# A change to a kernel

A Trainium2 kernel in Tile for eight cores. Each change is traced through the code before it is run; then its result is given, and at the end why.

## The inputs

From the reference program:

~~~python
D_MODEL = 1024
BATCH = 1
SEQ = 2048
DEPTH = 1
HEAD_DIM = 64
ATTN_WIDTH = 3 * D_MODEL // 4
N_ATTN_HEADS = ATTN_WIDTH // HEAD_DIM
CONV_WIDTH = D_MODEL - ATTN_WIDTH
MIX_WIDTH = ATTN_WIDTH + CONV_WIDTH
IN_WIDTH = 4 * ATTN_WIDTH + 4 * CONV_WIDTH
CONV_K = 3
DILATED_PATTERNS = ((128, 1), (512, 4), (2048, 16))
BLOCK = 128
ROPE_THETA = 10000.0
NORM_EPS = 1e-6
kernel_name = "hybrid_dilated_attn_shortconv_layer"
_drawn_inputs = setup_float32
def setup_float32(seed: int = 0) -> dict:
    key = jax.random.key(0)
    ks = jax.random.split(key, 6)
    x = jax.random.normal(ks[0], (BATCH, SEQ, D_MODEL), jnp.float32)
    norm_pre_g = 1.0 + 0.01 * jax.random.normal(ks[1], (D_MODEL,), jnp.float32)
    w_in = jax.random.normal(ks[2], (D_MODEL, IN_WIDTH), jnp.float32) * D_MODEL ** -0.5
    conv_w = jax.random.normal(ks[3], (CONV_K, CONV_WIDTH), jnp.float32) * CONV_K ** -0.5
    w_out = jax.random.normal(ks[4], (MIX_WIDTH, D_MODEL), jnp.float32) * MIX_WIDTH ** -0.5
    norm_post_g = 1.0 + 0.01 * jax.random.normal(ks[5], (D_MODEL,), jnp.float32)
    return {"x": x, "norm_pre_g": norm_pre_g, "w_in": w_in, "conv_w": conv_w,
            "w_out": w_out, "norm_post_g": norm_post_g}
def setup_float32(seed=0):
    import zlib
    import numpy as np
    out = dict(_drawn_inputs(seed))
    spreads = {}
    factors = {'norm_pre_g': 3.561, 'norm_post_g': 7.66}
    for name, (base, spread) in spreads.items():
        noise = np.random.default_rng([zlib.crc32(name.encode()), seed]).standard_normal(out[name].shape)
        drawn = base * np.exp(spread * noise) if base else spread * noise
        out[name] = __import__('jax').numpy.asarray(drawn.astype(out[name].dtype))
    for name, factor in factors.items():
        out[name] = (out[name] * factor).astype(out[name].dtype)
    return out
def setup_inputs():
    return {k: jnp.asarray(v).astype(jnp.bfloat16) for k, v in setup_float32(0).items()}
~~~

## The kernel

This version passes the check below.

~~~python
import numpy as np
import ml_dtypes
from concourse import mybir
import concourse.bass as bass
BF = mybir.dt.bfloat16
F32 = mybir.dt.float32
ACTF = mybir.ActivationFunctionType
ALU = mybir.AluOpType
NPBF = ml_dtypes.bfloat16
SHIFT = 24.0
LO, HI = float(NPBF(np.exp(-70.0))), float(NPBF(np.exp(70.0)))
def input_shard_spec():
    return {}
def _consts():
    pos = np.arange(2048, dtype=np.float64)
    inv = 10000.0 ** (-np.arange(32, dtype=np.float64) * 2.0 / 64)
    ang = inv[:, None] * pos[None, :]
    cos = np.tile(np.cos(ang), (4, 1))
    s = np.sin(ang)
    sin = np.concatenate([-s, s, -s, s], 0)
    cs = np.stack([cos, sin], 1).astype(NPBF)
    perm = np.zeros((128, 128))
    for p in range(128):
        perm[p ^ 32, p] = 1.0
    ident = np.eye(128)
    sq = np.stack([ident, perm], 1).astype(NPBF)
    k = np.arange(128)[:, None]
    mb = np.zeros((2, 128, 192))
    for par in range(2):
        a, i = np.divmod(np.arange(64), 32)
        q = 64 * a + 32 * par + i
        R, c = np.divmod(np.arange(64), 8)
        j4 = 16 * R + 8 * par + c
        R, c = np.divmod(np.arange(16), 2)
        j16 = 4 * R + 2 * par + c
        mb[par, :, 0:64] = k <= q[None]
        mb[par, :, 64:128] = k <= j4[None]
        for t in range(4):
            mb[par, :, 128 + 16 * t:144 + 16 * t] = k <= 32 * t + j16[None]
    mbp = np.zeros((2, 128, 128))
    for par in range(2):
        a, i = np.divmod(np.arange(64), 32)
        q = 64 * a + 32 * par + i
        R, c = np.divmod(np.arange(64), 8)
        j4 = 16 * R + 8 * par + c
        mbp[par, :, 0:64] = k >= q[None]
        mbp[par, :, 64:128] = k >= j4[None]
    qa = np.arange(128)[None]
    ma = np.broadcast_to(np.concatenate([k <= qa, k >= qa], 1)[None], (2, 128, 256))
    maskb = np.concatenate([mb, mbp, ma], 2).astype(NPBF)
    sel = np.zeros((8, 14, 128))
    for i in range(6):
        sel[i, i, 0:64] = 0.5
        if i >= 4:
            sel[i + 2, i, 64:128] = 0.5
    for i in range(4):
        for p in range(2):
            sel[2 * i + p, 6 + 2 * i + p, 64:128] = 0.5
    pair = (np.arange(128)[:, None] % 64 == np.arange(128)[None] % 64).astype(np.float32)
    hm = np.ones((8, 8), np.float32)
    hm[0, 0:2] = 0.0
    return cs, sq, maskb, sel.astype(NPBF), pair, hm
def _exact_consts():
    ang = np.arange(2048, dtype=np.float64)[:, None] * (10000.0 ** (-np.arange(32, dtype=np.float64) * 2.0 / 64))[None]
    c, s = np.cos(ang), np.sin(ang)
    rp = np.concatenate([c, c, -s, s], 1).astype(np.float32)
    qi = np.arange(128)[:, None]
    kj = np.arange(256)[None]
    ok = (qi + 128 - kj >= 0) & (qi + 128 - kj <= 128)
    mk = np.stack([ok, ok & (kj >= 128)], 0)
    return rp, np.where(mk, 0.0, -1e30).astype(np.float32), np.eye(128).astype(NPBF)
def exact_path(tc, ins, out):
    nc = tc.nc
    x = ins["x"][0]
    rp_d, mk_d, id_d = [nc.inline_tensor(a, name=f"ecst{i}") for i, a in enumerate(_exact_consts())]
    qkv = nc.dram_tensor("e_qkv", [2048, 2304], BF)
    gz = nc.dram_tensor("e_gz", [2048, 1280], F32)
    uz = nc.dram_tensor("e_uz", [2050, 256], F32)
    num = nc.dram_tensor("e_num", [3, 2048, 768], F32)
    md = nc.dram_tensor("e_md", [3, 2048, 24], F32)
    with tc.sbuf_pool(name="ec", bufs=1) as ec:
        idn = ec.tile([128, 128], BF, name="e_idn")
        nc.sync.dma_start(out=idn[:], in_=id_d[:, :])
        g8 = ec.tile([128, 1024], BF, name="e_g")
        nc.sync.dma_start(out=g8[:], in_=ins["norm_pre_g"].rearrange("(o d) -> o d", o=1).broadcast_to([128, 1024]))
        gp = ec.tile([128, 1024], BF, name="e_gp")
        nc.sync.dma_start(out=gp[:], in_=ins["norm_post_g"].rearrange("(o d) -> o d", o=1).broadcast_to([128, 1024]))
        cw = ec.tile([128, 3, 256], BF, name="e_cw")
        for j in range(3):
            nc.sync.dma_start(out=cw[:, j, :], in_=ins["conv_w"][j:j + 1, :].broadcast_to([128, 256]))
        mh = ec.tile([128, 1], F32, name="e_mh")
        nc.vector.memset(mh[:], -0.5)
        zr = ec.tile([2, 256], F32, name="e_zr")
        nc.vector.memset(zr[:], 0.0)
        nc.sync.dma_start(out=uz[0:2, :], in_=zr[:])
        def rms(wkp, xt):
            sq = wkp.tile([128, 1024], F32, name="e_sq")
            ss = wkp.tile([128, 1], F32, name="e_ss")
            nc.scalar.activation(sq[:], xt, ACTF.Square, accum_out=ss[:])
            nc.vector.tensor_scalar(ss[:], ss[:], 1.0 / 1024, 1e-6, op0=ALU.mult, op1=ALU.add)
            nc.gpsimd.tensor_tensor(ss[:], ss[:], mh[:], op=ALU.pow)
            return ss
        def silu(wkp, z, n, name):
            th = wkp.tile([128, n], F32, name=name)
            nc.scalar.activation(th[:], z, ACTF.Tanh, scale=0.5)
            nc.vector.tensor_scalar(th[:], th[:], 0.5, 0.5, op0=ALU.mult, op1=ALU.add)
            nc.vector.tensor_tensor(th[:], th[:], z, op=ALU.mult)
            return th
        with tc.sbuf_pool(name="e1", bufs=1) as e1, tc.psum_pool(name="ep1", bufs=2) as ep:
            wi = e1.tile([128, 8, 4096], BF, name="e_wi")
            nc.sync.dma_start(out=wi[:], in_=ins["w_in"].rearrange("(k p) e -> p k e", p=128))
            with tc.For_i(0, 16, 1) as i:
                r0 = i * 128
                xt = e1.tile([128, 1024], BF, name="e_x")
                nc.sync.dma_start(out=xt[:], in_=x[bass.ds(r0, 128), :])
                rp = e1.tile([128, 4, 32], F32, name="e_rp")
                nc.sync.dma_start(out=rp[:], in_=rp_d[bass.ds(r0, 128), :].rearrange("p (a f) -> p a f", a=4))
                rs = rms(e1, xt[:])
                h = e1.tile([128, 1024], BF, name="e_h")
                nc.vector.scalar_tensor_tensor(h[:], xt[:], rs[:], g8[:], op0=ALU.mult, op1=ALU.mult)
                hT = e1.tile([128, 8, 128], BF, name="e_hT")
                for k in range(8):
                    tp = ep.tile([128, 128], BF, name="e_tp")
                    nc.tensor.transpose(tp[:], h[:, 128 * k:128 * k + 128], idn[:])
                    nc.vector.tensor_copy(hT[:, k, :], tp[:])
                z = e1.tile([128, 4096], F32, name="e_z")
                for e in range(8):
                    ps = ep.tile([128, 512], F32, name="e_ps")
                    for k in range(8):
                        nc.tensor.matmul(ps[:], hT[:, k, :], wi[:, k, 512 * e:512 * e + 512], start=(k == 0), stop=(k == 7))
                    nc.scalar.activation(z[:, 512 * e:512 * e + 512], ps[:], ACTF.Copy)
                ro = e1.tile([128, 2304], BF, name="e_ro")
                zv = z[:, 0:1536].rearrange("p (h a f) -> p h a f", a=2, f=32)
                t1 = e1.tile([128, 24, 2, 32], F32, name="e_t1")
                t2 = e1.tile([128, 24, 2, 32], F32, name="e_t2")
                nc.vector.tensor_tensor(t1[:], zv, rp[:, 0:2, :].unsqueeze(1).to_broadcast([128, 24, 2, 32]), op=ALU.mult)
                for a in range(2):
                    nc.vector.tensor_tensor(t2[:, :, a, :], zv[:, :, 1 - a, :], rp[:, 2 + a, :].unsqueeze(1).to_broadcast([128, 24, 32]), op=ALU.mult)
                nc.vector.tensor_tensor(ro[:, 0:1536], t1[:].rearrange("p h a f -> p (h a f)"), t2[:].rearrange("p h a f -> p (h a f)"), op=ALU.add)
                nc.scalar.activation(ro[:, 1536:2304], z[:, 1536:2304], ACTF.Copy)
                nc.sync.dma_start(out=qkv[bass.ds(r0, 128), :], in_=ro[:])
                go = e1.tile([128, 1280], F32, name="e_go")
                nc.vector.tensor_copy(go[:, 0:768], silu(e1, z[:, 2304:3072], 768, "e_s1")[:])
                nc.vector.tensor_tensor(go[:, 768:1024], silu(e1, z[:, 3840:4096], 256, "e_s2")[:], z[:, 3328:3584], op=ALU.mult)
                nc.vector.memset(go[:, 1024:1280], 0.0)
                nc.sync.dma_start(out=gz[bass.ds(r0, 128), :], in_=go[:])
                u = e1.tile([128, 256], F32, name="e_u")
                nc.vector.tensor_tensor(u[:], z[:, 3072:3328], z[:, 3584:3840], op=ALU.mult)
                nc.sync.dma_start(out=uz[bass.ds(r0 + 2, 128), :], in_=u[:])
        for pi, d in enumerate((1, 4, 16)):
            with tc.sbuf_pool(name=f"e2_{d}", bufs=1) as e2, tc.psum_pool(name=f"ep2_{d}", bufs=2) as ep:
                nb = 16 // d
                with tc.For_i(0, 16, 1) as u:
                    res = u // nb
                    blk = u % nb
                    fst = (nb - blk) // nb
                    def rows(t, s, c0, c1):
                        return t[bass.ds(s, 128, d), c0:c1]
                    mk = e2.tile([128, 256], F32, name="e_mk")
                    nc.sync.dma_start(out=mk[:], in_=mk_d[bass.ds(fst, 1), :, :].rearrange("o p f -> p (o f)"))
                    cur = nc.s_assert_within(blk * (128 * d) + res, 0, 2047 - 127 * d, skip_runtime_bounds_check_because="blk < 16 // d and res < d")
                    prv = nc.s_assert_within((blk - 1 + fst) * (128 * d) + res, 0, 2047 - 127 * d, skip_runtime_bounds_check_because="the first block is its own predecessor")
                    qc = e2.tile([128, 2304], BF, name="e_qc")
                    nc.sync.dma_start(out=qc[:], in_=rows(qkv, cur, 0, 2304))
                    kp = e2.tile([128, 1536], BF, name="e_kp")
                    nc.sync.dma_start(out=kp[:], in_=rows(qkv, prv, 768, 2304))
                    nm = e2.tile([128, 768], F32, name="e_nm")
                    mo = e2.tile([128, 24], F32, name="e_mo")
                    for h2 in range(6):
                        tp = ep.tile([128, 3, 128], BF, name="e_tq")
                        for j, src in enumerate((qc[:, 128 * h2:128 * h2 + 128], kp[:, 128 * h2:128 * h2 + 128], qc[:, 768 + 128 * h2:896 + 128 * h2])):
                            nc.tensor.transpose(tp[:, j, :], src, idn[:])
                        qk = e2.tile([128, 3, 128], BF, name="e_qk")
                        nc.vector.tensor_copy(qk[:], tp[:])
                        for hh in range(2):
                            hd = 2 * h2 + hh
                            pr = slice(64 * hh, 64 * hh + 64)
                            sp_ = ep.tile([128, 256], F32, name="e_sp")
                            nc.tensor.matmul(sp_[:], qk[pr, 0, :], qk[pr, 1:3, :].rearrange("p a k -> p (a k)"), start=True, stop=True)
                            s = e2.tile([128, 256], F32, name="e_s")
                            nc.vector.scalar_tensor_tensor(s[:], sp_[:], 0.125, mk[:], op0=ALU.mult, op1=ALU.add)
                            nc.vector.reduce_max(mo[:, hd:hd + 1], s[:], axis=mybir.AxisListType.X)
                            ng = e2.tile([128, 1], F32, name="e_ng")
                            nc.vector.tensor_scalar(ng[:], mo[:, hd:hd + 1], -1.0, None, op0=ALU.mult)
                            p = e2.tile([128, 256], BF, name="e_p")
                            nc.scalar.activation(p[:], s[:], ACTF.Exp, bias=ng[:], accum_out=mo[:, 12 + hd:13 + hd])
                            pt = ep.tile([128, 2, 128], BF, name="e_pt")
                            for j in range(2):
                                nc.tensor.transpose(pt[:, j, :], p[:, 128 * j:128 * j + 128], idn[:])
                            pT = e2.tile([128, 2, 128], BF, name="e_pT")
                            nc.vector.tensor_copy(pT[:], pt[:])
                            op_ = ep.tile([128, 64], F32, name="e_op")
                            nc.tensor.matmul(op_[:], pT[:, 0, :], kp[:, 768 + 64 * hd:832 + 64 * hd], start=True, stop=False)
                            nc.tensor.matmul(op_[:], pT[:, 1, :], qc[:, 1536 + 64 * hd:1600 + 64 * hd], start=False, stop=True)
                            nc.vector.tensor_copy(nm[:, 64 * hd:64 * hd + 64], op_[:])
                    nc.sync.dma_start(out=rows(num[pi], cur, 0, 768), in_=nm[:])
                    nc.sync.dma_start(out=rows(md[pi], cur, 0, 24), in_=mo[:])
        with tc.sbuf_pool(name="e3", bufs=1) as e3, tc.psum_pool(name="ep3", bufs=2) as ep:
            wo = e3.tile([128, 8, 1024], BF, name="e_wo")
            nc.sync.dma_start(out=wo[:], in_=ins["w_out"].rearrange("(k p) d -> p k d", p=128))
            with tc.For_i(0, 16, 1) as i:
                r0 = i * 128
                nm = e3.tile([128, 3, 768], F32, name="e_nm3")
                mo = e3.tile([128, 3, 24], F32, name="e_mo3")
                for pi in range(3):
                    nc.sync.dma_start(out=nm[:, pi, :], in_=num[pi, bass.ds(r0, 128), :])
                    nc.sync.dma_start(out=mo[:, pi, :], in_=md[pi, bass.ds(r0, 128), :])
                go = e3.tile([128, 1280], F32, name="e_go3")
                nc.sync.dma_start(out=go[:], in_=gz[bass.ds(r0, 128), :])
                us = e3.tile([128, 3, 256], F32, name="e_us")
                for j in range(3):
                    nc.sync.dma_start(out=us[:, j, :], in_=uz[bass.ds(r0 + j, 128), :])
                xt = e3.tile([128, 1024], BF, name="e_x3")
                nc.sync.dma_start(out=xt[:], in_=x[bass.ds(r0, 128), :])
                mx = e3.tile([128, 12], F32, name="e_mx")
                nc.vector.tensor_tensor(mx[:], mo[:, 0, 0:12], mo[:, 1, 0:12], op=ALU.max)
                nc.vector.tensor_tensor(mx[:], mx[:], mo[:, 2, 0:12], op=ALU.max)
                w = e3.tile([128, 3, 12], F32, name="e_w")
                D = e3.tile([128, 12], F32, name="e_D")
                t = e3.tile([128, 12], F32, name="e_t")
                for pi in range(3):
                    nc.vector.tensor_tensor(w[:, pi, :], mo[:, pi, 0:12], mx[:], op=ALU.subtract)
                    nc.scalar.activation(w[:, pi, :], w[:, pi, :], ACTF.Exp)
                    if pi == 0:
                        nc.vector.tensor_tensor(D[:], w[:, 0, :], mo[:, 0, 12:24], op=ALU.mult)
                    else:
                        nc.vector.tensor_tensor(t[:], w[:, pi, :], mo[:, pi, 12:24], op=ALU.mult)
                        nc.vector.tensor_tensor(D[:], D[:], t[:], op=ALU.add)
                nc.vector.reciprocal(D[:], D[:])
                o = e3.tile([128, 12, 64], F32, name="e_o")
                for pi in range(3):
                    nc.vector.tensor_tensor(w[:, pi, :], w[:, pi, :], D[:], op=ALU.mult)
                    nv = nm[:, pi, :].rearrange("p (h e) -> p h e", h=12)
                    nc.vector.tensor_tensor(nv, nv, w[:, pi, :].unsqueeze(2).to_broadcast([128, 12, 64]), op=ALU.mult)
                    if pi == 1:
                        nc.vector.tensor_tensor(o[:], nm[:, 0, :].rearrange("p (h e) -> p h e", h=12), nv, op=ALU.add)
                    if pi == 2:
                        nc.vector.tensor_tensor(o[:], o[:], nv, op=ALU.add)
                mix = e3.tile([128, 1024], BF, name="e_mix")
                nc.vector.tensor_tensor(mix[:, 0:768], o[:].rearrange("p h e -> p (h e)"), go[:, 0:768], op=ALU.mult)
                for j in range(3):
                    nc.vector.tensor_tensor(us[:, j, :], us[:, j, :], cw[:, j, :], op=ALU.mult)
                    if j:
                        nc.vector.tensor_tensor(us[:, 0, :], us[:, 0, :], us[:, j, :], op=ALU.add)
                nc.vector.tensor_tensor(mix[:, 768:1024], us[:, 0, :], go[:, 768:1024], op=ALU.mult)
                mT = e3.tile([128, 8, 128], BF, name="e_mT")
                for k in range(8):
                    tp = ep.tile([128, 128], BF, name="e_tp3")
                    nc.tensor.transpose(tp[:], mix[:, 128 * k:128 * k + 128], idn[:])
                    nc.vector.tensor_copy(mT[:, k, :], tp[:])
                y = e3.tile([128, 1024], F32, name="e_y")
                for hf in range(2):
                    ps = ep.tile([128, 512], F32, name="e_ps3")
                    for k in range(8):
                        nc.tensor.matmul(ps[:], mT[:, k, :], wo[:, k, 512 * hf:512 * hf + 512], start=(k == 0), stop=(k == 7))
                    nc.scalar.activation(y[:, 512 * hf:512 * hf + 512], ps[:], ACTF.Copy)
                rs = rms(e3, y[:])
                nc.vector.scalar_tensor_tensor(y[:], y[:], rs[:], gp[:], op0=ALU.mult, op1=ALU.mult)
                ot = e3.tile([128, 1024], BF, name="e_ot")
                nc.vector.tensor_tensor(ot[:], y[:], xt[:], op=ALU.add)
                nc.sync.dma_start(out=out[bass.ds(r0, 128), :], in_=ot[:])
def kernel(tc, ins, outs):
    nc = tc.nc
    out = outs[0][0]
    with tc.sbuf_pool(name="fl", bufs=1) as fl:
        bsum = fl.tile([1, 1], F32, name="bsum")
        bint = fl.tile([1, 1], mybir.dt.int32, name="bint")
        main_path(tc, ins, out, bsum, bint)
        bad = nc.values_load(bint[:], min_val=0, max_val=1)
        with tc.If(bad != 0):
            exact_path(tc, ins, out)
def main_path(tc, ins, out, bsum, bint):
    nc = tc.nc
    x = ins["x"][0]
    w_in, w_out, conv_w = ins["w_in"], ins["w_out"], ins["conv_w"]
    cs_d, sq_d, mb_d, sel_d, pair_d, hm_d = [
        nc.inline_tensor(a, name=f"cst{i}") for i, a in enumerate(_consts())
    ]
    pid = nc.sync.partition_id()
    pidg = nc.gpsimd.partition_id()
    pidv = nc.vector.partition_id()
    parv = (pidv % 2) * 32
    with (
        tc.sbuf_pool(name="sb", bufs=1) as sb,
        tc.sbuf_pool(name="wk", bufs=2) as wk,
        tc.sbuf_pool(name="pp", bufs=4) as pp,
        tc.sbuf_pool(name="w1", bufs=1) as w1,
        tc.psum_pool(name="pm", bufs=2) as pm,
        tc.psum_pool(name="pst", bufs=4) as pst,
        tc.psum_pool(name="po", bufs=1) as po,
    ):
        xo = sb.tile([128, 2, 1024], BF, name="xo")
        for a in range(2):
            nc.sync.dma_start(
                out=xo[:, a, :],
                in_=x.rearrange("(t n) d -> t n d", t=4)[2 * a:2 * a + 2, bass.ds(pid * 64, 64), :])
        xh = sb.tile([8, 1024], BF, name="xh")
        hm = sb.tile([8, 1], F32, name="hm")
        cs = sb.tile([128, 2, 2048], BF, name="cs")
        sq = sb.tile([128, 2, 128], BF, name="sq")
        nc.scalar.dma_start(out=sq[:], in_=sq_d[:, :, :])
        ident = sq[:, 0, :]
        perm = sq[:, 1, :]
        g8 = sb.tile([14, 128], BF, name="g8")
        nc.scalar.dma_start(out=g8[0:8, :], in_=ins["norm_pre_g"].rearrange("(k p) -> k p", k=8))
        nc.scalar.dma_start(out=g8[8:14, :], in_=conv_w.rearrange("j (a p) -> (j a) p", p=128))
        wgc = sb.tile([128, 8, 1792], BF, name="wgc")
        wgc_src = w_in[:, 2304:4096].rearrange("(k p) e -> p k e", p=128)
        for a, b in ((0, 384),):
            nc.sync.dma_start(out=wgc[:, :, a:b], in_=wgc_src[:, :, a:b])
        wqkv = sb.tile([128, 3, 8, 128], BF, name="wqkv")
        offa = nc.s_assert_within(pid * 128 - ((pid + 2) // 8) * 192, 0, 704, skip_runtime_bounds_check_because="pid is in range(8)")
        offb = (pid // 2) * 128 + 64
        offag = nc.s_assert_within(pidg * 128 - ((pidg + 2) // 8) * 192, 0, 704, skip_runtime_bounds_check_because="pid is in range(8)")
        for o_ in (offa, offb):
            c_ = 0 if o_ is offa else 64
            nc.sync.dma_start(out=wqkv[:, 1, :, c_:c_ + 64],
                              in_=w_in[:, bass.ds(o_ + 768, 64)].rearrange("(k p) e -> p k e", p=128))
        nc.sync.dma_start(out=cs[:, :, 0:512], in_=cs_d[:, :, 0:512])
        nc.sync.dma_start(out=xh[0:2, :], in_=x[bass.ds((pid * 64 + 2046) % 2048, 2), :])
        nc.sync.dma_start(out=xh[2:8, :], in_=x[510:2046, :].rearrange("(t n) d -> t n d", n=512)[:, bass.ds(pid * 64, 2), :])
        nc.sync.dma_start(out=hm[:], in_=hm_d[bass.ds(pid, 1), :].rearrange("o p -> p o"))
        mh = sb.tile([128, 1], F32, name="mh")
        nc.vector.memset(mh[:], -0.5)
        nsh = sb.tile([128, 1], F32, name="nsh")
        nc.vector.memset(nsh[:], -SHIFT)
        one8 = sb.tile([8, 1], F32, name="one8")
        nc.vector.memset(one8[:], 1.0)
        V1 = sb.tile([128, 16, 192], BF, name="V1")
        V4 = sb.tile([128, 16, 192], BF, name="V4")
        V16 = sb.tile([128, 16, 192], BF, name="V16")
        nc.gpsimd.memset(V1[:, :, 64:128], 1.0)
        ho = sb.tile([128, 2, 1024], BF, name="ho")
        wu = sb.tile([128, 512], BF, name="wu")
        nc.vector.memset(wu[:], 0.0)
        for i in range(10):
            wps = pst.tile([128, 512], F32, name="s")
            nc.tensor.matmul(wps[:], wu[:, 0:128], wu[:], start=True, stop=True)
        ssq = [sb.tile([128, 1], F32, name=f"ss{a}") for a in range(2)]
        rr = [sb.tile([128, 1], F32, name=f"rr{a}") for a in range(2)]
        for a in range(2):
            nc.scalar.activation(ho[:, a, :], xo[:, a, :], ACTF.Square, accum_out=ssq[a][:])
            nc.vector.tensor_scalar(rr[a][:], ssq[a][:], 1.0 / 1024, 1e-6, op0=ALU.mult, op1=ALU.add)
            nc.gpsimd.tensor_tensor(rr[a][:], rr[a][:], mh[:], op=ALU.pow)
            nc.vector.tensor_scalar(ho[:, a, :], xo[:, a, :], rr[a][:], None, op0=ALU.mult)
        gps = pst.tile([128, 14], BF, name="s")
        nc.tensor.transpose(gps[:], g8[:], ident[0:14, 0:14])
        gT = sb.tile([128, 8], F32, name="gT")
        nc.vector.tensor_copy(gT[:], gps[:, 0:8])
        cwT = sb.tile([128, 6], F32, name="cwT")
        nc.vector.tensor_scalar(cwT[:], gps[:, 8:14], 0.5, None, op0=ALU.mult)
        hT = sb.tile([128, 8, 4, 66], BF, name="hT")
        for a in range(2):
            for k4 in range(2):
                tp = pst.tile([128, 4, 128], BF, name="s")
                for kk in range(4):
                    k = 4 * k4 + kk
                    nc.tensor.transpose(tp[:, kk, :], ho[:, a, 128 * k:128 * k + 128], ident)
                for kk in range(4):
                    k = 4 * k4 + kk
                    o_ = hT[:, k, 2 * a:2 * a + 2, 2:66]
                    i_ = tp[:, kk, :].rearrange("p (t i) -> p t i", t=2)
                    if k4 == 0:
                        nc.vector.tensor_scalar(o_, i_, gT[:, k:k + 1], None, op0=ALU.mult)
                    else:
                        nc.scalar.activation(o_, i_, ACTF.Copy, scale=gT[:, k:k + 1])
        ev = [sb.tile([128, 8, 512], BF, name=f"ev{t}") for t in range(4)]
        rc = [sb.tile([128, 8, 64], BF, name=f"rc{t}") for t in range(4)]
        dn = [sb.tile([8, 96], BF, name=f"dn{t}") for t in range(4)]
        bad8 = sb.tile([1, 8, 4], BF, name="bad8")
        badc = sb.tile([8, 4], F32, name="badc")
        with tc.collective(replica_groups=[list(range(8))],
                           shared_outs=[e[:] for e in ev + rc + dn + [bad8]], sems=14) as cc:
            mb = sb.tile([128, 576], BF, name="mb")
            sel = sb.tile([8, 14, 128], BF, name="sel")
            pair = sb.tile([128, 128], F32, name="pair")
            wo = sb.tile([128, 8, 1024], BF, name="wo")
            gp = sb.tile([128, 512], BF, name="gp")
            xr = sb.tile([128, 4, 512], BF, name="xr")
            def gather(t):
                n = cc.remote_dma_broadcast_einops(ev[t][:], hT[:, :, t, 2:66], remote_sem=cc.sems[t],
                                                   repeat="R p k f -> S p k (R f)")
                cc.wait_inc(cc.sems[t], n, acquire=[ev[t][:]])
            def load_qv(m):
                nc.gpsimd.dma_start(out=wqkv[:, m, :, 0:64],
                                    in_=w_in[:, bass.ds(offag + 768 * m, 64)].rearrange("(k p) e -> p k e", p=128))
                nc.gpsimd.dma_start(out=wqkv[:, m, :, 64:128],
                                    in_=w_in[:, bass.ds((pidg // 2) * 128 + 64 + 768 * m, 64)].rearrange("(k p) e -> p k e", p=128))
            def load_rope(eng, h):
                eng.dma_start(out=cs[:, :, 512 * h:512 * h + 512], in_=cs_d[:, :, 512 * h:512 * h + 512])
            def load_w(eng, a, b):
                eng.dma_start(out=wgc[:, :, a:b], in_=wgc_src[:, :, a:b])
            def load_wo(a):
                nc.sync.dma_start(out=wo[:, a:a + 4, :], in_=w_out.rearrange("(k p) d -> p k d", p=128)[:, a:a + 4, :])
            def load_out():
                nc.sync.dma_start(out=pair[:], in_=pair_d[:, :])
                for h in range(2):
                    nc.sync.dma_start(out=gp[64 * h:64 * h + 64, :], in_=ins["norm_post_g"][512 * h:512 * h + 512].rearrange("(o d) -> o d", o=1).broadcast_to([64, 512]))
                    nc.sync.dma_start(out=xr[64 * h:64 * h + 64, :, :],
                                      in_=x.rearrange("(t n) d -> n t d", t=4)[bass.ds(pid * 64, 64), :, 512 * h:512 * h + 512])
            ssh = sb.tile([8, 1], F32, name="ssh")
            hh = sb.tile([8, 1024], BF, name="hh")
            rh = sb.tile([8, 1], F32, name="rh")
            def halo():
                nc.scalar.activation(hh[:], xh[:], ACTF.Square, accum_out=ssh[:])
                nc.vector.tensor_scalar(rh[:], ssh[:], 1.0 / 1024, 1e-6, op0=ALU.mult, op1=ALU.add)
                nc.gpsimd.tensor_tensor(rh[:], rh[:], mh[0:8, :], op=ALU.pow)
                nc.vector.tensor_scalar(hh[:], xh[:], rh[:], hm[:], op0=ALU.mult, op1=ALU.mult)
            def halo_t():
                tph = pst.tile([128, 8, 8], BF, name="s")
                for k in range(8):
                    nc.tensor.transpose(tph[:, k, :], hh[:, 128 * k:128 * k + 128], ident[0:8, 0:8])
                nc.vector.tensor_tensor(hT[:, :, :, 0:2], tph[:].rearrange("p k (t i) -> p k t i", t=4),
                                        gT[:].unsqueeze(2).unsqueeze(3).to_broadcast([128, 8, 4, 2]), op=ALU.mult)
            sg = sb.tile([128, 6, 256], BF, name="sg")
            hTo = hT[:, :, :, 2:66]
            def silu2(dst, ps):
                th = w1.tile([128, 256], F32, name="th")
                nc.scalar.activation(th[:], ps, ACTF.Tanh, scale=0.5)
                nc.vector.scalar_tensor_tensor(dst, th[:], 1.0, ps, op0=ALU.add, op1=ALU.mult)
            def gate(i):
                ps = pst.tile([128, 512], F32, name="s")
                for k in range(8):
                    nc.tensor.matmul(ps[:, 0:256], wgc[:, k, 128 * i:128 * i + 128], hTo[:, k], start=(k == 0), stop=(k == 7))
                silu2(sg[:, i, :], ps[:, 0:256])
            cv = sb.tile([128, 2, 256], BF, name="cv")
            def conv(a):
                def proj(c, halo):
                    ps = pm.tile([128, 512], F32, name="mm")
                    n = 264 if halo else 256
                    for k in range(8):
                        nc.tensor.matmul(ps[:, 0:n], wgc[:, k, 768 + 256 * c + 128 * a:768 + 256 * c + 128 * a + 128],
                                         hT[:, k] if halo else hTo[:, k], start=(k == 0), stop=(k == 7))
                    return ps[:, 0:n]
                ch = proj(0, True)
                chs = w1.tile([128, 264], F32, name="chs")
                nc.scalar.activation(chs[:], ch, ACTF.Copy)
                yield
                c_c = proj(2, True)
                u = w1.tile([128, 4, 66], F32, name="u")
                nc.vector.tensor_tensor(u[:].rearrange("p t i -> p (t i)"), chs[:], c_c, op=ALU.mult)
                y = w1.tile([128, 4, 64], F32, name="y")
                nc.vector.tensor_scalar(y[:], u[:, :, 0:64], cwT[:, a:a + 1], None, op0=ALU.mult)
                for j in (1, 2):
                    nc.vector.scalar_tensor_tensor(y[:], u[:, :, j:j + 64], cwT[:, 2 * j + a:2 * j + a + 1], y[:], op0=ALU.mult, op1=ALU.add)
                yield
                cb = proj(1, False)
                y2 = w1.tile([128, 256], F32, name="y2")
                nc.vector.tensor_tensor(y2[:], y[:].rearrange("p t i -> p (t i)"), cb, op=ALU.mult)
                yield
                gc = proj(3, False)
                sgc = w1.tile([128, 256], F32, name="sgc")
                silu2(sgc[:], gc)
                nc.vector.tensor_tensor(cv[:, a, :], y2[:], sgc[:], op=ALU.mult)
                yield
            K = sb.tile([128, 2048], BF, name="K")
            Qs = [sb.tile([128, 512], BF, name=f"Q{t}") for t in range(4)]
            def proj_pieces(t):
                def pr(m):
                    ps = pm.tile([128, 512], F32, name="mm")
                    for k in range(8):
                        nc.tensor.matmul(ps[:], wqkv[:, m, k, :], ev[t][:, k, :], start=(k == 0), stop=(k == 7))
                    z = wk.tile([128, 512], BF, name="z")
                    nc.scalar.activation(z[:], ps[:], ACTF.Copy)
                    t1 = wk.tile([128, 512], BF, name="t1")
                    nc.vector.tensor_tensor(t1[:], z[:], cs[:, 0, 512 * t:512 * t + 512], op=ALU.mult)
                    return z, t1
                def rot(z, t1):
                    pr_ = pm.tile([128, 512], F32, name="mm")
                    nc.tensor.matmul(pr_[:], perm, z[:], start=True, stop=True)
                    t2 = wk.tile([128, 512], BF, name="t2")
                    nc.vector.tensor_tensor(t2[:], pr_[:], cs[:, 1, 512 * t:512 * t + 512], op=ALU.mult)
                    return t1, t2
                zk = pr(1)
                yield
                pv = pm.tile([128, 512], F32, name="mm")
                def vv(j):
                    for k in range(8):
                        nc.tensor.matmul(pv[:, 128 * j:128 * j + 128], ev[t][:, k, 128 * j:128 * j + 128], wqkv[:, 2, k, :],
                                         start=(k == 0), stop=(k == 7))
                vv(0)
                vv(1)
                yield
                vv(2)
                vv(3)
                v1v = V1[:, 4 * t:4 * t + 4, :].rearrange("p b (c e) -> p b c e", c=3)[:, :, 0::2, :]
                nc.vector.tensor_copy(v1v, pv[:].rearrange("p (b c e) -> p b c e", b=4, c=2))
                for j in range(4):
                    src = V1[:, 4 * t + j, :]
                    d4 = V4[32 * j:32 * j + 32, 4 * t:4 * t + 4, :]
                    d16 = V16[32 * t + 8 * j:32 * t + 8 * j + 8, :, :]
                    nc.sync.dma_start(out=d4, in_=src)
                    nc.sync.dma_start(out=d16, in_=src)
                t1, t2 = rot(*zk)
                nc.vector.tensor_tensor(K[:, 512 * t:512 * t + 512], t1[:], t2[:], op=ALU.add)
                yield
                zq = pr(0)
                yield
                t1, t2 = rot(*zq)
                Q = Qs[t]
                nc.vector.tensor_tensor(Q[0:64, :], t1[0:64, :], t2[0:64, :], op=ALU.add)
                nc.vector.tensor_tensor(
                    Q[64:128, 0:256].rearrange("p (r i) -> p r i", r=8),
                    t1[64:128, :].rearrange("p (r i) -> p r i", r=8)[:, :, bass.ds(parv, 32)],
                    t2[64:128, :].rearrange("p (r i) -> p r i", r=8)[:, :, bass.ds(parv, 32)], op=ALU.add)
                yield
            def attn_pieces(t):
                Q = Qs[t]
                oA = po.tile([128, 512], F32, name="oA")
                oB = po.tile([128, 256], F32, name="oB")
                first = [True, True]
                QA, QB, KA, KB = Q[0:64, :], Q[64:128, :], K[0:64, :], K[64:128, :]
                def scores(blocks, nA, m, aoff, moff):
                    n, nB = len(blocks), nA // 2
                    sA = pst.tile([128, 512], F32, name="s")
                    sB = pst.tile([128, 256], F32, name="s")
                    for i, (ks, vt, qa, qb) in enumerate(blocks):
                        nc.tensor.matmul(sA[0:m, nA * i:nA * i + nA], KA[:, ks], QA[:, qa], start=True, stop=True)
                        nc.tensor.matmul(sB[0:m, nB * i:nB * (i + 1)], KB[:, ks], QB[:, qb], start=True, stop=True)
                    pA = pp.tile([128, 512], BF, name="pA")
                    pB = pp.tile([128, 256], BF, name="pB")
                    nc.scalar.activation(pA[0:m, 0:nA * n], sA[0:m, 0:nA * n], ACTF.Exp, scale=0.125, bias=nsh[0:m, :])
                    a = pA[0:m, 0:n * nA].rearrange("p (b q) -> p b q", b=n)
                    nc.vector.tensor_tensor(a, a, mb[0:m, 320 + aoff:320 + aoff + nA].unsqueeze(1).to_broadcast([m, n, nA]), op=ALU.mult)
                    nc.scalar.activation(pB[0:m, 0:nB * n], sB[0:m, 0:nB * n], ACTF.Exp, scale=0.125, bias=nsh[0:m, :])
                    b = pB[0:m, 0:n * nB].rearrange("p (b q) -> p b q", b=n)
                    nc.vector.tensor_tensor(b, b, mb[0:m, moff:moff + nB].unsqueeze(1).to_broadcast([m, n, nB]), op=ALU.mult)
                    return pA, pB
                def pvs(p, blocks, nA, m):
                    pA, pB = p
                    for i, (ks, vt, qa, qb) in enumerate(blocks):
                        nc.tensor.matmul(oA[:, qa], vt[0:m, 0:128], pA[0:m, nA * i:nA * i + nA], start=first[0], stop=False, skip_group_check=True)
                        first[0] = False
                    for i, (ks, vt, qa, qb) in enumerate(blocks):
                        nc.tensor.matmul(oB[:, qb], vt[0:m, 64:192], pB[0:m, nA // 2 * i:nA // 2 * (i + 1)], start=first[1], stop=False, skip_group_check=True)
                        first[1] = False
                S_ = slice
                c0 = 4 * t
                def d1(bs, d):
                    return [(S_(128 * (b - d), 128 * (b - d) + 128), V1[:, b - d, :], S_(128 * (b - c0), 128 * (b - c0) + 128), S_(64 * (b - c0), 64 * (b - c0) + 64)) for b in bs]
                def d4(tk):
                    return [(S_(512 * tk + r, 512 * tk + 512, 4), V4[:, 4 * tk + r, :], S_(r, 512, 4), S_(r, 256, 4)) for r in range(4)]
                jobs = [(d1(range(c0, c0 + 4), 0), 128, 128, 0, 0),
                        (d1(range(max(c0, 1), c0 + 4), 1), 128, 128, 128, 192)]
                if t:
                    jobs.append((d4(t - 1), 128, 128, 128, 256))
                jobs.append((d4(t), 128, 128, 0, 64))
                jobs.append(([(S_(r, 512 * (t + 1), 16), V16[:, r, :], S_(r, 512, 16), S_(r, 256, 16)) for r in range(16)], 32, 32 * (t + 1), 32 * t, 128 + 16 * t))
                ps = {}
                for i in range(len(jobs) + 2):
                    if i < len(jobs):
                        ps[i] = scores(*jobs[i])
                        yield
                    if i >= 2:
                        pvs(ps.pop(i - 2), *jobs[i - 2][:3])
                        yield
                tA = wk.tile([128, 512], BF, name="tA")
                tB = wk.tile([128, 256], BF, name="tB")
                nc.vector.tensor_copy(tA[:], oA[:])
                nc.scalar.activation(tB[:], oB[:], ACTF.Copy)
                s_ = cc.sems[4 + t]
                n = cc.remote_dma_broadcast_einops(rc[t][0:64], tA[0:64, :], remote_sem=s_, rearrange="R p (S f) -> S p R f")
                n += cc.remote_dma_broadcast_einops(dn[t][:, 0:64], tA[64:65, :], remote_sem=s_, rearrange="R p (S f) -> S (R p) f")
                n += cc.remote_dma_broadcast_einops(rc[t][64:128, 0:4, :].rearrange("p a (b f) -> p (a b) f", b=2), tB[64:128, :], remote_sem=s_, rearrange="R p (S f) -> S p R f")
                n += cc.remote_dma_broadcast_einops(dn[t][:, 64:96], tB[0:1, :], remote_sem=s_, rearrange="R p (S f) -> S (R p) f")
                cc.wait_inc(s_, n, acquire=[rc[t][:], dn[t][:]])
                yield
            def out_pieces(t):
                cl = wk.tile([8, 96], BF, name="cl")
                nc.vector.tensor_scalar(cl[:], dn[t][:], LO, HI, op0=ALU.max, op1=ALU.min)
                rdb = wk.tile([8, 96], BF, name="rdb")
                with nc.allow_low_precision("bf16 reciprocal of a bf16 sum"):
                    nc.vector.reciprocal(rdb[:], cl[:])
                nc.vector.tensor_copy(rc[t][64:128, 4:6, :], rc[t][0:64, 6:8, :])
                m1 = wk.tile([128, 6, 64], BF, name="m1")
                nc.vector.tensor_tensor(m1[:], rc[t][:, 0:6, :], sg[:, :, 64 * t:64 * t + 64], op=ALU.mult)
                yield
                rb = pm.tile([128, 6, 64], F32, name="mm")
                for i in range(6):
                    nc.tensor.matmul(rb[:, i, :], sel[:, i, :], rdb[:, 0:64], start=True, stop=(i >= 4), skip_group_check=True)
                    if i < 4:
                        for p in range(2):
                            nc.tensor.matmul(rb[:, i, 32 * p:32 * p + 32], sel[:, 6 + 2 * i + p, :], rdb[:, 64:96], start=False, stop=(p == 1), skip_group_check=True)
                mx = wk.tile([128, 6, 64], BF, name="mx")
                nc.vector.tensor_tensor(mx[:], m1[:], rb[:], op=ALU.mult)
                yield
                yp = pm.tile([128, 512], F32, name="mm")
                for i in (6, 7, 0, 1, 2, 3, 4, 5):
                    lhs = mx[:, i, :] if i < 6 else cv[:, i - 6, 64 * t:64 * t + 64]
                    for h in range(2):
                        nc.tensor.matmul(yp[64 * h:64 * h + 64, :], lhs, wo[:, i, 512 * h:512 * h + 512], start=(i == 6), stop=(i == 5), skip_group_check=True)
                ne = wk.tile([8, 96], BF, name="ne")
                nc.vector.scalar_tensor_tensor(ne[:], cl[:], 1.0, dn[t][:], op0=ALU.mult, op1=ALU.not_equal, accum_out=badc[:, t:t + 1])
                if t == 3:
                    bp = pm.tile([1, 4], F32, name="mm")
                    nc.tensor.matmul(bp[:], one8[:], badc[:], start=True, stop=True)
                    bs = sb.tile([1, 4], BF, name="bs")
                    nc.vector.tensor_copy(bs[:], bp[:])
                    n = cc.remote_dma_broadcast_einops(bad8[:], bs[:], remote_sem=cc.sems[12], repeat="R p f -> S p R f")
                    cc.wait_inc(cc.sems[12], n, acquire=[bad8[:]])
                jk = w1.tile([128, 512], BF, name="jk")
                sy = wk.tile([128, 1], F32, name="sy")
                nc.scalar.activation(jk[:], yp[:], ACTF.Square, accum_out=sy[:])
                f0 = wk.tile([128, 512], BF, name="f0")
                nc.vector.tensor_tensor(f0[:], yp[:], gp[:], op=ALU.mult)
                yield
                p1 = pst.tile([128, 1], F32, name="s")
                nc.tensor.matmul(p1[:], pair[:], sy[:], start=True, stop=True)
                ry = wk.tile([128, 1], F32, name="ry")
                nc.vector.tensor_scalar(ry[:], p1[:], 1.0 / 1024, 1e-6, op0=ALU.mult, op1=ALU.add)
                nc.gpsimd.tensor_tensor(ry[:], ry[:], mh[:], op=ALU.pow)
                nh = 2 if t == 3 else 1
                w = 512 // nh
                for h in range(nh):
                    c_ = slice(w * h, w * h + w)
                    fo = wk.tile([128, 512], BF, name="fo")
                    nc.vector.scalar_tensor_tensor(fo[:, 0:w], f0[:, c_], ry[:], xr[:, t, c_], op0=ALU.mult, op1=ALU.add)
                    dst = ev[t][:].rearrange("p r f -> p (r f)")[:, 4096 // nh * h:4096 // nh * (h + 1)].rearrange("p (r f) -> p r f", r=8)
                    n = cc.remote_dma_broadcast_einops(dst, fo[:, 0:w], remote_sem=cc.sems[8 + t + 2 * h], repeat="R p f -> S p R f")
                    cc.wait_inc(cc.sems[8 + t + 2 * h], n, acquire=[dst])
                if t == 3:
                    nc.vector.tensor_reduce(bsum[:], bad8[:].rearrange("p r f -> p (r f)"), axis=mybir.AxisListType.X, op=ALU.add)
                    nc.vector.tensor_scalar(bint[:], bsum[:], 0.0, None, op0=ALU.is_gt)
                yield
            def store(t):
                nh = 2 if t == 3 else 1
                w = 512 // nh
                for h in range(nh):
                    for d in range(2):
                        src = ev[t][64 * d:64 * d + 64].rearrange("p r f -> p (r f)")[:, 4096 // nh * h:4096 // nh * (h + 1)].rearrange("p (r f) -> p r f", r=8)
                        o0 = 512 * d + w * h
                        nc.sync.dma_start(out=out[512 * t:512 * t + 512, o0:o0 + w].rearrange("(r i) d -> i r d", i=64), in_=src)
            with tc.manual_schedule(engines={mybir.EngineType.PE, mybir.EngineType.Pool, mybir.EngineType.SP, mybir.EngineType.DVE}):
                A = [attn_pieces(t) for t in range(4)]
                P = [proj_pieces(t) for t in range(4)]
                O = [out_pieces(t) for t in range(4)]
                C = [conv(a) for a in range(2)]
                env = {f"{n}{i}": g for n, gs in (("A", A), ("P", P), ("O", O), ("C", C)) for i, g in enumerate(gs)}
                def run(order):
                    for w in order.split():
                        if w[0] == "G":
                            gate(int(w[1]))
                        else:
                            next(env[w])
                def warm(n):
                    for i in range(n):
                        wps = pst.tile([128, 512], F32, name="s")
                        nc.tensor.matmul(wps[:], wu[:, 0:128], wu[:], start=True, stop=True)
                gather(0)
                load_qv(2)
                load_qv(0)
                load_w(nc.gpsimd, 384, 768)
                nc.gpsimd.dma_start(out=mb[:], in_=mb_d[bass.ds(pidg % 2, 1), :, :].rearrange("o p f -> p (o f)"))
                gather(1)
                load_rope(nc.gpsimd, 1)
                run("G0 G1 P0 G2 P0 P0 P0 G3 P0")
                halo()
                load_w(nc.sync, 768, 1280)
                load_w(nc.sync, 1280, 1792)
                run("A0 G4 A0 G5 A0 P1")
                gather(2)
                halo_t()
                run("A0 P1 A0 C0 P1 A0 C0 P1 A0 C0 A0 P1 A0 C0")
                load_rope(nc.sync, 2)
                nc.sync.dma_start(out=sel[:], in_=sel_d[:, :, :])
                load_wo(4)
                load_wo(0)
                run("A1")
                gather(3)
                run("P2 A1 C1 A1 P2 A1 C1 A1 P2 A1 C1 A1 P2 A1 C1 A1 P2 A1 A1")
                load_rope(nc.sync, 3)
                load_out()
                run("A2 O0 A2 P3 A2 P3 A2 O0 A2 P3 A2 O0 A2 P3 A2 O0 A2 P3 A2 A2")
                run("A3 O1 A3 A3 O1 A3 A3 O1 A3 A3 O1 A3")
                store(0)
                run("O2 A3 O2 A3 O2 A3")
                store(1)
                warm(3)
                run("O2 O3")
                warm(4)
                run("O3")
                warm(3)
                run("O3 O3")
                store(2)
                store(3)
                for k, g in env.items():
                    assert next(g, None) is None
~~~

## The check

Each version is built for the chip and then run in the instruction-level simulator with its race detector on. The run must end, and the outputs must be finite and agree with the reference within bounds. A version can fail by a data race, a semaphore race, a deadlock, NaN or inf, wrong values, a read of memory that it has not written, or a refusal by the build. The simulator fills memory that was never written with NaN and refuses most reads of bytes that still belong to an earlier tile. Tile gives a tile its slot at its first write; tiles of one tag take their slots in the order in which the code first writes them, while other ready work may be reordered; a deadlock over slots is found when the kernel is built.

## Change 1, to the kernel above

~~~diff
--- before.py
+++ after.py
@@ -550,9 +550,9 @@
                 for i in range(len(jobs) + 2):
                     if i < len(jobs):
                         ps[i] = scores(*jobs[i])
-                        yield
                     if i >= 2:
                         pvs(ps.pop(i - 2), *jobs[i - 2][:3])
+                    if i >= 1:
                         yield
                 tA = wk.tile([128, 512], BF, name="tA")
                 tB = wk.tile([128, 256], BF, name="tB")
@@ -655,29 +655,31 @@
                 load_rope(nc.gpsimd, 1)
                 run("G0 G1 P0 G2 P0 P0 P0 G3 P0")
                 halo()
+                run("G4 G5")
                 load_w(nc.sync, 768, 1280)
                 load_w(nc.sync, 1280, 1792)
-                run("A0 G4 A0 G5 A0 P1")
+                run("A0")
                 gather(2)
+                run("P1")
                 halo_t()
-                run("A0 P1 A0 C0 P1 A0 C0 P1 A0 C0 A0 P1 A0 C0")
+                run("A0 P1 A0 P1 C0 A0 P1 C0 A0 P1 C0 A0 C0")
                 load_rope(nc.sync, 2)
                 nc.sync.dma_start(out=sel[:], in_=sel_d[:, :, :])
                 load_wo(4)
                 load_wo(0)
-                run("A1")
+                run("C1 A1")
                 gather(3)
-                run("P2 A1 C1 A1 P2 A1 C1 A1 P2 A1 C1 A1 P2 A1 C1 A1 P2 A1 A1")
+                run("P2 C1 A1 P2 C1 A1 P2 C1 A1 O0 P2 A1 O0 P2 A1 O0")
                 load_rope(nc.sync, 3)
                 load_out()
-                run("A2 O0 A2 P3 A2 P3 A2 O0 A2 P3 A2 O0 A2 P3 A2 O0 A2 P3 A2 A2")
-                run("A3 O1 A3 A3 O1 A3 A3 O1 A3 A3 O1 A3")
+                run("A2 P3 A1 O0 A2 P3 A2")
                 store(0)
-                run("O2 A3 O2 A3 O2 A3")
+                run("P3 A2 O1 P3 A2 O1 P3 A2 O1 A3 A2 O1 A3")
                 store(1)
-                warm(3)
-                run("O2 O3")
-                warm(4)
+                run("A3 A3 O2 A3 O2 A3 O2 A3")
+                warm(2)
+                run("O3 O2")
+                warm(5)
                 run("O3")
                 warm(3)
                 run("O3 O3")
~~~

### Trace

1. The diff, hunk by hunk.
   - `attn_pieces`: the yield after `scores` goes. One yield per trip remains, under `if i >= 1`. It touches tags `s`, `pA`, `pB`, banks `oA`, `oB`, and the number of `next` calls.
   - Schedule: `G4 G5` move before the two `load_w` calls, and `gather(2)` and `halo_t()` shift against A0 and P1.
   - The A0/P1/C0 order changes, and `C1` moves before `gather(3)`.
   - O0 pieces enter the P2/A1 phase, one A1 piece falls after `load_out()`, and `store(0)` moves earlier.
   - The A2/P3/O1/A3/O2/O3 order and the warm counts change.

2. Does each generator get exactly its number of `next` calls? The tail asserts `next(g, None) is None`, so one more piece fails the build, while one call too many raises StopIteration.
   - A0 has 4 jobs, trips i=0..5. Yields come at i=1..5, which is 5, plus the final yield: 6. A1, A2 and A3 have 5 jobs, trips 0..6: 6 plus 1 is 7.
   - P yields: after `zk`, after `vv(1)`, after K, after `zq`, at the end: 5. C: 4. O: after m1, after mx, after f0, at the end: 4.

3. Counting the new strings.
   - A0: `A0` is 1, and the long run "A0 P1 A0 P1 C0 A0 P1 C0 A0 P1 C0 A0 C0" has 5, total 6. P1: one alone plus 4 is 5. C0: 4.
   - C1: 1 in "C1 A1", then three in the P2 run, 4. P2: "P2 C1 A1 P2 C1 A1 P2 C1 A1 O0 P2 A1 O0 P2 A1 O0" has 5. A1: 1 + 5 = 6, plus one in "A2 P3 A1 O0 A2 P3 A2", 7.
   - O0: 3 + 1 = 4. A2: 3 in that run, then "P3 A2 O1 P3 A2 O1 P3 A2 O1 A3 A2 O1 A3" has 4, total 7. P3: 2 + 3 = 5. O1: 4.
   - A3: 2, then "A3 A3 O2 A3 O2 A3 O2 A3" has 5, total 7. O2: 3 + 1 = 4. O3: 1 + 1 + 2 = 4. G0 to G5 each once. All counts fit.

4. Does any piece read a tile before the code writes it? K and V for attention t come from P t piece 3, and Q from P t piece 5.
   - A0 first runs after P0 has run four times ("G0 G1 P0 G2 P0 P0 P0 G3 P0"): that string holds P0, P0, P0, P0, P0, five. Q0 is done.
   - A1 first runs at "C1 A1", after P1's fifth piece in the preceding run. Good.
   - A2 first runs at "A2 P3 A1 O0...", after P2's five. A3 first runs after the fifth P3: the run has P3 three times before `O1 A3`, and two came earlier. Good.

5. Is `ev[t]` gathered before P t, and overwritten only after its last reader? P1 needs `gather(1)`, which is early. P2 needs `gather(2)`, P3 needs `gather(3)`; both precede. `hT` columns 2:66 are written before all gathers; `halo_t` writes only columns 0:2, while the gather sources are 2:66.

6. O t piece 4 broadcasts the result into `ev[t]` on every core. Remote cores may still be reading their `ev[t]` for projections. What closes this? O0's last piece needs `rc`/`dn` data only from A0's broadcast of all cores, since `wait_inc(s_, n, acquire=[rc[t][:], dn[t][:]])` counts all eight. A core sends A0's result after its P0 matmuls, because A0 uses Q0, the last product of P0, as well as K and V. Each core's PE order puts P0 before A0. So the rc arrival from every core implies every P0 read finished. The same holds for t=1, 2, 3.

7. `rc[t]`, `dn[t]` and `sems` are per t and unmoved: sems 0-3, 4-7, 8-11, with t=3, h=1 on 8+3+2=13, and 12 for bad8. No semaphore is reused, so a moved call cannot let one increment satisfy another's wait.

8. Order of collectives against matching operations on other cores: all cores run the same program. Could a wait placed earlier block the send it needs? O0's first piece comes after A0's send (its last piece, in the earlier run). O1 first runs in "P3 A2 O1...", after A1's seventh piece. A3's seventh piece ends its run just before `warm(2)`; O3 comes after. A2's seventh piece is the `A2` before the last O1; O2 starts later. Every wait follows its own core's send in program order.

9. Operands of O0 now read earlier. `sel` is loaded before `load_wo`, before P2. `wo` likewise. Piece 1 needs `sg` for G0..G5: done. Piece 3 reads `cv` for a=0 and a=1 and `gp`.
   - O0's third piece is the last `O0` in the P2 run, with C1's fourth piece three triples in: done earlier.
   - `gp` and `xr` are written only by `load_out()`, called after this run. Where is `gp` read? In piece 3: `nc.vector.tensor_tensor(f0[:], yp[:], gp[:], op=ALU.mult)`, before the third yield.
   - The third `next` on O0 is executed in run("P2 C1 A1 ... P2 A1 O0"), and `load_out()` follows. So the read of `gp` is traced before its first write.

10. Could the count of O0 pieces be off? Calls before `load_out()`: "A1 O0 P2 A1 O0 P2 A1 O0" is three. Piece 1 ends after m1, piece 2 after mx, piece 3 runs yp, ne, sy, f0 and yields. f0 is inside piece 3. In the passing code `load_out()` preceded every O0 call, so the change removes that order.

11. What then happens at the `gp` read? Dependencies are tracked in traced order, so the read waits for no load, and Tile gives `gp` a slot only at a first write. The write is later, in `load_out()`. The tile has no written bytes at that read, giving either a refusal while the kernel is traced or scheduled, or NaN bytes in the simulator. `pair` and `xr` are first read in piece 4, which is the `O0` after `load_out()`, so those are ordered.

12. Other places. PSUM: tags mm 2, s 4, oA and oB 1 each make 8 banks, unchanged. A pair of score trips before a yield uses s four times; the exps free them in order. `pA` has 4 buffers, at most three live jobs. `oA` of A2 is written at "A2 P3 A1": i=0 and 1 of A2 only score, with no `pvs` in its first piece. A1's seventh piece, reading `oA`, comes before A2's second piece. The exps that read `sA` and `sB` are written before the next job's score matmuls, so no cycle over `s`. `store(0)` follows O0's fourth call.

13. Weighing. The counts, gathers and slot orders close. The riskiest moved read that does not close is `gp` in O0 piece 3, ahead of `load_out()`, on every schedule. The forecast is a read of memory that was never written; a build-time surfacing of the same fault is the next likeliest form.

Verdict before the run: it reads memory that it has not written, or goes out of bounds (chance of passing: 4 in 100).

### Result

The version read memory that it had not written, or went out of bounds.

~~~text
concourse.bass_interp.WorkerFailure: Worker process crashed during simulation: 1 (exit code 1), 4 (exit code 1), 5 (exit code 1), 7 (exit code 1), 8 (exit code 1)
Worker 1 raised RuntimeError: Attempt to read data for sbuf tensor gp_255 (id: 49) accessed memory that's uninitialized
(The other workers' errors are in this exception's `raised`, and on stderr.)
~~~

## Trying a fix

Steps 9 to 11 found it: "sbuf tensor gp_255" in worker 1's message is `gp`, read as uninitialized by the third O0 piece. The repair must trace `load_out()` ahead of that piece; placing it after `load_wo(0)` also covers `pair` and `xr` and keeps the new O0 order.

~~~diff
--- before.py
+++ after.py
@@ -668,9 +668,9 @@
                 load_wo(4)
                 load_wo(0)
+                load_out()
                 run("C1 A1")
                 gather(3)
                 run("P2 C1 A1 P2 C1 A1 P2 C1 A1 O0 P2 A1 O0 P2 A1 O0")
                 load_rope(nc.sync, 3)
-                load_out()
                 run("A2 P3 A1 O0 A2 P3 A2")
                 store(0)
~~~

The loads of `gp`, `pair` and `xr` are now written before any O0 piece is traced, so each read has a producer to wait for. The loads depend on no computed tile, so their earlier place in the SP order adds no cycle; tile sizes and generator counts stay the same. The remaining risk is a fault behind the crash: a race or slot cycle in the rearranged A, P and O pieces. The trace's counts and bank order argue against one. Chance of passing: 88 in 100.

The patched version passed the check.

The run confirms that the `gp` read now waits for its load, and that no second fault lay behind the crash in the simulator; the patched version was not run on a chip. The patch cures the fault and keeps the new O0 order. It gives up the later place of `load_out()`: its five loads now stand ahead of P2's copies on the SP queue. A place after `gather(3)`, before the P2 run, would order them too.

## Why change 1 failed

Dependencies follow the traced order, so a load written after a read cannot serve it; the rule comes from the code's order and the message. In the passing kernel `load_out()` preceded `run("A2 O0 A2 P3 ...")`, the first line with any O0.

On a chip the same program would multiply by whatever bytes SBUF held, so the first 512 rows of output (t = 0) would be wrong: harm by the code's order, not run.

The trace in hindsight. Step 9 decided it, and steps 10 and 11 confirmed it. False words: step 2, "one more piece fails the build": a bare `yield` gives None, so `next(g, None) is None` holds for a generator with a piece left over and merely runs that piece; only a call too many raises. The counts fit, so nothing turned on it. Step 4, "P0 has run four times": "G0 G1 P0 G2 P0 P0 P0 G3 P0" holds five, as the same step then says. Step 12, "`oA` of A2 is written at "A2 P3 A1"", is false, as the rest of that sentence shows: A2's first piece only scores, and its first `pvs` is in its second piece, after A1's seventh. Step 11 offered two forms, a refusal while the kernel is traced or scheduled, or NaN bytes in the simulator; the result is neither, since the simulator itself refused the read. The counts in step 3 and the orders in steps 5 to 8 agree with the patched version's pass, in the simulator only.

To carry over. When pieces of a generator are moved earlier in a hand-written schedule, list every tile each moved piece reads and check that the load call writing it is issued before that piece.
